# A change to a kernel

A Trainium2 kernel in raw Bass for eight cores. Each change is traced through the code before it is run; then its result is given, and at the end why.

## The inputs

From the reference program:

~~~python
D_MODEL = 1024
BATCH = 1
SEQ = 1024
DEPTH = 1
CHUNK = 64
RMS_EPS = 1e-6
LN_EPS = 1e-5
D_FF = 2816
DN_HEADS = 8
DN_DK = 128
DN_DV = 128
DN_CONV = 4
DN_QK = DN_HEADS * DN_DK
DN_V = DN_HEADS * DN_DV
GM_GROUPS = 8
GM_WIDTH = 1024
GM_CH = GM_WIDTH // GM_GROUPS
GM_CHUNK = 128
D_IN = 2 * DN_QK + 2 * DN_V + 2 * DN_HEADS + 2 * GM_WIDTH + 2 * D_MODEL
kernel_name = "hybrid_deltanet_gmlp_macaron"
_drawn_inputs = setup_inputs
def setup_inputs(seed: int = 0) -> dict:
    key = jax.random.key(seed)
    ks = iter(jax.random.split(key, 32))
    f32 = jnp.float32
    def dense(shape, fan_in):
        return jax.random.normal(next(ks), shape, f32) * (fan_in ** -0.5)
    def gain(shape):
        return 1.0 + 0.05 * jax.random.normal(next(ks), shape, f32)
    L = DEPTH
    x = jax.random.normal(next(ks), (BATCH, SEQ, D_MODEL), f32)
    ffn1_norm_w = gain((L, D_MODEL))
    ffn1_w_gate = dense((L, D_MODEL, D_FF), D_MODEL)
    ffn1_w_up = dense((L, D_MODEL, D_FF), D_MODEL)
    ffn1_w_down = dense((L, D_FF, D_MODEL), D_FF)
    mix_norm_w = gain((L, D_MODEL))
    w_in = dense((L, D_MODEL, D_IN), D_MODEL)
    dn_conv_w = dense((L, DN_CONV, 2 * DN_QK + DN_V), DN_CONV)
    dn_a_log = jnp.log(jax.random.uniform(next(ks), (L, DN_HEADS), f32, 1.0, 16.0))
    dt = jnp.exp(jax.random.uniform(next(ks), (L, DN_HEADS), f32, np.log(1e-3), np.log(1e-1)))
    dn_dt_bias = dt + jnp.log(-jnp.expm1(-dt))
    dn_out_norm_w = gain((L, DN_DV))
    dn_w_o = dense((L, DN_V, D_MODEL), DN_V)
    sgu_norm_w = gain((L, GM_WIDTH))
    sgu_norm_b = 0.02 * jax.random.normal(next(ks), (L, GM_WIDTH), f32)
    sgu_w_s = 0.5 * dense((L, GM_GROUPS, GM_CHUNK, GM_CHUNK), GM_CHUNK)
    sgu_b = gain((L, GM_GROUPS, GM_CHUNK))
    gmlp_w_o = dense((L, GM_WIDTH, D_MODEL), GM_WIDTH)
    w_out = dense((L, D_MODEL, D_MODEL), D_MODEL)
    ffn2_norm_w = gain((L, D_MODEL))
    ffn2_w_gate = dense((L, D_MODEL, D_FF), D_MODEL)
    ffn2_w_up = dense((L, D_MODEL, D_FF), D_MODEL)
    ffn2_w_down = dense((L, D_FF, D_MODEL), D_FF)
    final_norm_w = gain((D_MODEL,))
    return {"x": x, "ffn1_norm_w": ffn1_norm_w, "ffn1_w_gate": ffn1_w_gate, "ffn1_w_up": ffn1_w_up,
            "ffn1_w_down": ffn1_w_down, "mix_norm_w": mix_norm_w, "w_in": w_in, "dn_conv_w": dn_conv_w,
            "dn_a_log": dn_a_log, "dn_dt_bias": dn_dt_bias, "dn_out_norm_w": dn_out_norm_w,
            "dn_w_o": dn_w_o, "sgu_norm_w": sgu_norm_w, "sgu_norm_b": sgu_norm_b, "sgu_w_s": sgu_w_s,
            "sgu_b": sgu_b, "gmlp_w_o": gmlp_w_o, "w_out": w_out, "ffn2_norm_w": ffn2_norm_w,
            "ffn2_w_gate": ffn2_w_gate, "ffn2_w_up": ffn2_w_up, "ffn2_w_down": ffn2_w_down,
            "final_norm_w": final_norm_w}
def setup_inputs(seed=0):
    import zlib
    import numpy as np
    out = dict(_drawn_inputs(seed))
    spreads = {}
    factors = {'dn_out_norm_w': 3.534,
     'sgu_norm_w': 8.0,
     'sgu_norm_b': 32.94,
     'sgu_b': 3.664,
     'ffn2_norm_w': 3.222}
    for name, (base, spread) in spreads.items():
        noise = np.random.default_rng([zlib.crc32(name.encode()), seed]).standard_normal(out[name].shape)
        drawn = base * np.exp(spread * noise) if base else spread * noise
        out[name] = __import__('jax').numpy.asarray(drawn.astype(out[name].dtype))
    for name, factor in factors.items():
        out[name] = (out[name] * factor).astype(out[name].dtype)
    return out
~~~

## The kernel

This version passes the check below. Parts that the changes do not touch are left out, as marked.

~~~python
import concourse.bass as bass
import numpy as np
from concourse import mybir
from contextlib import ExitStack
P = 128
CORES = 8
SEQ = 1024
OWN = SEQ // CORES
HALVES = 2
HALF = SEQ // HALVES
D = 1024
DT = D // P
# ... lines 13 to 15 left out
HEADS = 8
TAPS = 4
C = 128
NCH = HALF // C
# ... lines 20 to 29 left out
LATE = 3
# ... lines 31 to 39 left out
STAGES = ("G", "tk", "kk", "KS") + tuple(f"{n}{l}" for l in range(1, 5) for n in ("xp", "up")) + (
    "x5", "u5", "x6", "u6", "TR", "Kv")
# ... lines 42 to 44 left out
class Unit:
    def __init__(self, kind, p, i, g, u, slots, kts):
        self.kind, self.p, self.i, self.g, self.u, self.slots, self.kts = kind, p, i, g, u, slots, kts
class Plan:
    def __init__(self):
        self.units, self.kts, self.at = [], [], {}
    def unit(self, kind, p=0, i=0, g=0, kts=()):
        n = len(self.kts)
        x = Unit(kind, p, i, g, len(self.units), list(range(n, n + len(kts))), list(kts))
        self.units.append(x)
        self.kts += [(x, s) for s in range(len(kts))]
        self.at[kind, p, i, g] = x
        return x
def make_plan():
    plan = Plan()
    ffn, kv = [], []
    for p in range(HALVES):
# ... lines 62 to 67 left out
        ffn.append(f)
        names = [("k", h) for h in range(HEADS)]
        names.insert(2, ("ab", 0))
        names += [("v", h) for h in range(HEADS if p == 0 else HEADS - LATE)]
        for kind, after in (("abT", 1), ("cum", 2)) + ((("xs", 1), ("xd", 3)) if p == 0 else ()):
# ... lines 73 to 75 left out
    def blocks(out, kind, n, slots=DT // KPS):
        for b in range(n):
            x = plan.unit(kind, 0, b, 0, [KPS] * slots)
            out += [(x, s) for s in range(slots)]
    def bare(out, kind):
        out += [(plan.unit(kind, 0, b), None) for b in range(NB)]
    mid += [(plan.unit("v", 1, hd, 0, [DT]), 0) for hd in range(HEADS - LATE, HEADS)]
# ... lines 83 to 94 left out
    def paired(out, kind):
        both = [plan.unit(kind, 0, b) for b in range(2)]
        per = DT // KPS // 2
        for part in range(2):
            for x in both:
                for s in range(part * per, part * per + per):
                    x.slots.append(len(plan.kts))
                    x.kts.append(KPS)
                    plan.kts.append((x, s))
                    out.append((x, s))
    paired(tail, "ya")
    paired(tail, "wo")
    paired(tail, "gu2")
    for b in range(2, GU2):
        x = plan.unit("gu2", 0, b, 0, [KPS] * (DT // KPS))
        tail += [(x, s) for s in range(DT // KPS)]
    blocks(tail, "dn2", NB, FT // KPS)
    return plan, ffn, kv, mid, tail
def cost(piece):
    u, s = piece
    return {"k": 4, "v": 4, "gate": 4, "up": 4, "down": 4, "q": 2}.get(u.kind, 1 if s is not None else 0.4)
def spread_over(pieces, chunks, stages, chunk_weights):
    places = [(c, s) for c in chunks for s in STAGES]
    weights = [w * stages.get(s[:2], 1) for w in chunk_weights for s in STAGES]
    out, done, took, reached = {}, 0, 0.0, 0.0
    scale = sum(map(cost, pieces)) / sum(weights)
    for place, w in zip(places, weights):
        reached += w * scale
        n = done
        while n < len(pieces) and (took + cost(pieces[n]) / 2 <= reached or place == places[-1]):
            took += cost(pieces[n])
# ... lines 126 to 138 stand in the diff
    first_wo, first_gu2 = U["wo", 0, 0, 0].slots[0], U["gu2", 0, 0, 0].slots[0]
    ctx = ExitStack()
    with ctx:
        KB = 1024
        here = [(nc.sbuf_base + 63) // 64 * 64]
        def region(size):
            at = here[0]
            here[0] += (size + 31) // 32 * 32
            return at
        def tile(name, shape, dt, at):
            return nc.alloc_sbuf_tensor_at(name, shape, dt, offset=at)
        def new(name, shape, dt=f32):
            return tile(name, shape, dt, region(int(np.prod(shape[1:])) * 4))
        XH_AT, XL_AT, HH_AT, HL_AT, H_AT, K_AT, V_AT = (region(16 * KB) for _ in range(7))
        half = [P, DT, HALF]
        xh, xl = tile("xh", half, f32r, XH_AT), tile("xl", half, f32r, XL_AT)
        hh, hl = tile("hh", half, f32r, HH_AT), tile("hl", half, f32r, HL_AT)
        h = tile("h", half, f32, H_AT)
        kf, vf = tile("kf", half, f32, K_AT), tile("vf", half, f32, V_AT)
        DN_AT = here[0]
        dn = {(n, g): new(f"dn_{n}{g}", [P, HG, w]) for n, w in (
            ("S", P), ("TT", P), ("Tf", 2 * B32), ("X", P), ("D", P), ("AT", P), ("Ktm", P), ("V", P), ("NT", P),
            ("TTc", B32), ("Tc", B32), ("Xc", B32), ("X6", 2 * B32)) for g in range(2)}
        DN_SIZE = here[0] - DN_AT
        bound, blocks = new("bound", [P, P]), new("blocks", [P, 6, B32])
# ... lines 164 to 169 left out
        def tail_tile(name, dt):
            e_at[0] += 4 * KB
            assert e_at[0] <= DN_AT + DN_SIZE
            return tile(name, [P, DT * P], dt, e_at[0] - 4 * KB)
        raws += [tail_tile(f"w_raw{s}", f32) for s in range(RAW_RING, RAW_RING + 2)]
        raws += [tile(f"w_raw{RAW_RING + 2 + j}", [P, DT * P], f32, at) for j, at in enumerate(
# ... lines 176 to 179 left out
        raws += [tile(f"w_raw{len(raws) + j}", [P, DT * P], f32, at + 4 * KB * (j % 4)) for j, at in enumerate(
# ... lines 181 to 199 left out
        for n in range(len(plan.kts)):
            b = raw_buffer(n)
            raw_of.append(b)
            seen[b] = seen.get(b, 0) + 1
            raw_fills.append(2 if b in RAW_YA else seen[b])
            raw_after.append(user.get(b))
# ... lines 206 to 217 left out
        lnb, la, ngb, eg, kd, gl = (new(n, [P, NCH * HEADS]) for n in ("lnb", "la", "ngb", "eg", "kd", "gl"))
# ... lines 219 to 222 left out
        assert here[0] <= nc.sbuf_usable_end, (here[0], nc.sbuf_usable_end)
# ... lines 224 to 255 left out
        bank = {(g, n): aux[2 * g + n][:, :].rearrange("p (h i) -> p h i", h=HG) for g in range(2) for n in range(2)}
# ... lines 257 to 268 left out
        setup, delta_zero, pad, masks_r = sem("setup"), sem("delta_zero"), sem("pad"), sem("masks_r")
# ... lines 270 to 273 left out
        l2 = {n: sem(f"l2_{n}") for n in ("sq", "sum", "ln", "inv", "used")}
        ab = {n: sem(f"ab_{n}") for n in ("z", "act", "dve", "cols", "gv", "gact")}
        ds = {n: sem(f"dn_{n}") for n in (
            "G", "D", "tk", "Kd", "kk", "NT", "L0", "TT", "T", "qk", "AT", "qS", "qd", "tv", "V",
            "KS", "eKS", "Rr", "xp", "X", "up", "x5", "X5", "u5", "T5", "x6", "X6", "u6", "T6", "TR", "vn", "o", "Kv",
# ... lines 279 to 286 left out
        for units in kv:
            for u in units:
                if u.kind in ("k", "v"):
                    conv_index[u] = len(conv_index)
        for u, _s in mid:
# ... lines 292 to 298 left out
        late = {u for u, _s in mid if u in conv_index}
        Q_SILU = conv_index[U["q", 1, 0, 0]]
        def bank_read(u):
# ... lines 302 to 316 left out
            if k == "qs":
                return l2["used"], L2_Q + u.i + 1
# ... lines 319 to 327 left out
        def cols(t, g, c):
            o = (c % NCH) * HEADS + HG * g
            return bc_row(t[:, o:o + HG], P)
        def head_col(t, g, c, hd):
            o = (c % NCH) * HEADS + HG * g + hd
            return t[:, o:o + 1]
        def heads(g):
            return slice(HG * g, HG * g + HG)
        def own_chunk(c):
            return slice((c % NCH) * C, (c % NCH) * C + C)
        LAST = 2 * NCH - 1
        V_LATER = (NCH, LAST)
        lane = slice(LANE_A, LANE_A + HEADS)
        def l2_batch(p, b):
            return [(p * HEADS + hd, hd) for hd in range(HG * b, HG * b + HG)]
        def by_pool(n):
            return plan.kts[n][0].kind in ("k", "ab", "v")
        def lo_done(n):
            return w_ready_pool if by_pool(n) else w_ready, sum(by_pool(m) == by_pool(n) for m in range(n + 1) if not plain(m))
        def hi_done(n):
            return w_hi_done, sum(not plain(m) for m in range(n + 1))
        def released(use):
            n, role = use
            return slot_used(n) if role == "split" or plain(n) else lo_done(n)
        def slot_used(n):
            u, s = plan.kts[n]
            if s == len(u.slots) - 1:
# ... lines 355 to 362 stand in the diff
        h2_flips = {(U["wo", 0, 1, 0], 2): 0, (U["gu2", 0, 0, 0], 1): 1}
        hidden_after = {(U["gu2", 0, b + 1, 0], 3): b for b in range(1, GU2 - 1)}
        hidden_after[U["gu2", 0, 2, 0], 1] = 0
        hidden_after[U["dn2", 0, 0, 0], 3] = GU2 - 1
        def hidden_bank(b):
            return bank[b // 2 % 2, b % 2][:, 0:2, :]
        def split_lead(n):
            return SPLIT_RING - 1 if first_mid <= n < first_wo else SPLIT_RING if n < first_mid else SPLIT_RING_E
        def slot_source(n):
            u, s = plan.kts[n]
            if u.kind == "down":
                t0 = sum(FF_GROUPS[:u.g])
                return w_down1[u.i][:, t0:t0 + u.kts[0], :].rearrange("p k m -> p (k m)")
            t = {"gate": w_gate1, "up": w_up1, "q": w_q, "k": w_k, "v": w_v}.get(u.kind)
            if t is not None:
                return t[u.i].rearrange("p k m -> p (k m)")
            if u.kind == "ab":
                return w_ba.rearrange("p k m -> p (k m)")
            if u.kind in PROJ:
                return w_mix[PROJ.index(u.kind) * NB + u.i, s]
            return {"yb": w_yb, "ya": w_ya, "wo": w_out, "gu2": w_gu2, "dn2": w_dn2}[u.kind][u.i, s]
        def slot_width(n):
            u, s = plan.kts[n]
            if u.kind == "ab":
                return DT * AB
# ... lines 388 to 390 left out
        def _(sp):
# ... lines 392 to 395 left out
            for n in range(1, len(plan.kts)):
                b, before = raw_of[n], raw_after[n]
                if before is not None:
                    sp.wait_ge(*released(before))
                if n == first_tail:
                    sp.wait_ge(acc_done, U["v", 1, HEADS - 1, 0].u + 1)
                if n >= first_gu2 and b >= RAW_RING and before is None:
# ... lines 403 to 417 left out
        def _(pool):
# ... lines 419 to 432 left out
            for n in filter(by_pool, range(len(plan.kts))):
                u = plan.kts[n][0]
                if u is U["ab", 0, 0, 0]:
# ... lines 436 to 442 left out
                for at in range(0, w, BLK // 2):
                    part = slice(at, at + BLK // 2)
                    last = tt(los[b][:, part], raws[r][:, part], his[b][:, part].bitcast(f32), ALU.subtract)
                last.then_inc(w_ready_pool, 1)
                if u is U["k", 0, 3, 0]:
# ... lines 448 to 465 left out
        def _(act):
            A = nc.scalar.activation
            done = [0]
            def splits(through):
                while done[0] <= min(through, len(plan.kts) - 1):
                    n = done[0]
                    done[0] += 1
                    if plain(n):
                        continue
                    w, b, r = slot_width(n), split_of[n], raw_of[n]
                    act.wait_ge(w_loaded[r], 16 * raw_fills[n])
                    for use in split_after[n]:
                        act.wait_ge(*released(use))
                    A(his[b][:, 0:w], raws[r][:, 0:w], ACT.Copy).then_inc(w_hi_done, 1)
            def ahead(n):
                splits(n + split_lead(n))
# ... lines 482 to 485 left out
            def root(i, source, ready=None):
                act.wait_ge(*(ready or (nm["sums"], (i + 1) // 2 + 1)))
                A(col[i][:, 0:NCH], source[:, 0:NCH], ACT.Sqrt, bias=consts[:, 0:1], scale=1.0 / D).then_inc(nm["root"], 1)
# ... lines 489 to 491 left out
            def ffn_piece(u):
                ahead(u.slots[0])
                if u.kind == "gate":
                    act.wait_ge(ff["gate"], ffi(u) + 1)
                    A(gate_s[:, :], gate_s[:, :], ACT.Silu).then_inc(ff["silu"], 1)
                elif u.kind == "up":
                    act.wait_ge(ff["prod"], ffi(u) + 1)
                    A(hh[:, u.i - sum(FF_GROUPS[:u.g]), :], up_s[:, :], ACT.Copy).then_inc(ff["hi"], 1)
                elif u.g == len(FF_GROUPS) - 1:
                    i = 2 * u.p + 1
                    act.wait_ge(ff["down"], dni(u) + 1)
                    A(xh[:, u.i, :], h[:, u.i, :], ACT.Copy, scale=vecs[:, V_NM + u.i:V_NM + u.i + 1]).then_inc(nm["hi"], 1)
                    square(i, u.i)
            def l2_inverse(batch):
                for e, j in batch:
                    act.wait_ge(l2["sum"], e + 1)
                    A(aux[j % HG][:, :], aux[j % HG][:, :], ACT.Ln, bias=consts[:, 2:3]).then_inc(l2["ln"], 1)
                for e, j in batch:
                    act.wait_ge(l2["ln"], e + 1)
                    A(aux[j % HG][:, :], aux[j % HG][:, :], ACT.Exp, scale=-0.5).then_inc(l2["inv"], 1)
            def l2_square(e, t, w):
                act.wait_ge(cv["silu"], conv_index[w] + 1)
                if e >= 2:
                    act.wait_ge(l2["sum"], e - 1)
                A((gate_s, up_s)[e % 2][:, :], t, ACT.Square).then_inc(l2["sq"], 1)
            def beta_decay(p):
                act.wait_ge(ab["z"], p + 1)
                A(ab_y[0:AB, :], ab_z[0:AB, :], ACT.Copy).then_inc(ab["act"], 1)
                A(ab_t[0:AB, :], ab_z[0:AB, :], ACT.Abs, bias=vecs[0:AB, V_DT:V_DT + 1]).then_inc(ab["act"], 1)
                A(a_rate[lane, 0:1], vecs[lane, V_AL:V_AL + 1], ACT.Exp).then_inc(ab["act"], 1)
                act.wait_ge(ab["act"], 5 * p + 2)
                A(ab_t[0:AB, :], ab_t[0:AB, :], ACT.Exp, scale=-1.0).then_inc(ab["act"], 1)
                act.wait_ge(ab["act"], 5 * p + 4)
                A(ab_t[0:AB, :], ab_t[0:AB, :], ACT.Ln, bias=consts[0:AB, 4:5]).then_inc(ab["act"], 1)
            def kv_pieces(p):
                for u in kv[p]:
                    at = u.kind, u.i
                    a = acc[u.u % NACC]
                    if at == ("k", 1):
                        root(2 * p + 1, aux[0])
                    if u.kind == "ab":
                        broadcast(2 * p + 1, aux[0])
                    if u.kind == "xs":
                        root(2, a, (acc_done, u.u + 1))
                    if u.kind == "xd":
                        broadcast(2, a, (acc_done, u.u + 1))
                    if u.kind == "cum":
                        act.wait_ge(ab["gv"], 2 * p + 2)
                        A(eg[:, :], a[:, 0:NCH * HEADS], ACT.Exp).then_inc(ab["gact"], 1)
                        A(gl[:, :], a[:, NCH * HEADS:2 * NCH * HEADS], ACT.Exp).then_inc(ab["gact"], 1)
                        A(kd[:, :], kd[:, :], ACT.Exp).then_inc(ab["gact"], 1)
# ... lines 543 to 555 stand in the diff
                        act.wait_ge(cv["done"], conv_index[w] + 1)
                        t = {"k": kf, "v": vf}[w.kind][:, w.i, :]
                        A(t, t, ACT.Silu).then_inc(cv["silu"], 1)
                        if w.kind == "k" and w.i < HG:
                            l2_square(p * HEADS + w.i, kf[:, w.i, :], w)
                    if u.kind == "k" and u.i >= HG + 2:
                        l2_square(p * HEADS + u.i - 2, kf[:, u.i - 2, :], U["k", p, u.i - 2, 0])
                    if at == ("k", 3):
                        beta_decay(p)
                    if at == ("k", 5):
                        l2_inverse(l2_batch(p, 0))
                    if at == ("v", 4 - 2 * p):
                        l2_inverse(l2_batch(p, 1))
                        if p:
                            for k in range(DT):
                                A(xn[:, k, 0:XN], h[:, k, HALF - XN:HALF], ACT.Copy, scale=vecs[:, V_NM + k:V_NM + k + 1])\
                                    .then_inc(pr["xn"], 1)
            def stage(c, s):
                for g in range(2):
                    B = lambda n: dn[n, g][:, :, :]
                    if s == "G":
                        act.wait_ge(ds["G"], dv(c, g))
                        if c:
                            act.wait_ge(ds["NT"], dv(c - 1, g))
                        for hd in range(HG):
                            last = A(dn["D", g][:, hd, :], bank[g, 1][:, hd, :], ACT.Exp, bias=head_col(ngb, g, c, hd))
# ... lines 582 to 605 left out
                    elif s == "x6":
                        act.wait_ge(ds["x6"], dv(c, g))
# ... lines 608 to 615 left out
            def mid_piece(u, s):
                if s is not None:
                    ahead(u.slots[s])
                    if s < len(u.slots) - 1:
                        return
                rc = col[3][:, NCH - 1:NCH]
                o = slice(BLK * u.i, BLK * u.i + BLK)
                if u.kind in PROJ:
                    act.wait_ge(acc_done, u.u + 1)
                    dst = {"gv": gv, "gu": gu, "go": go, "ga": ga, "gb": gb}[u.kind]
                    f = {"gv": ACT.Gelu, "gu": ACT.Gelu, "go": ACT.Silu}.get(u.kind, ACT.Sigmoid)
# ... lines 627 to 630 left out
                elif u.kind == "q" and u.i % HG == HG - 1:
# ... lines 632 to 636 left out
                    A(q_sq[b][:, :], t, ACT.Square).then_inc(l2["sq"], 1)
                elif u.kind == "qs" and u.i == NB - 1:
                    for b in range(NB):
                        t = acc[U["qs", 0, b, 0].u % NACC]
                        act.wait_ge(acc_done, U["qs", 0, b, 0].u + 1)
                        A(t[:, :], t[:, :], ACT.Ln, bias=consts[:, 2:3]).then_inc(l2["ln"], 1)
                    for b in range(NB):
                        t = acc[U["qs", 0, b, 0].u % NACC]
                        act.wait_ge(l2["ln"], L2_Q + b + 1)
                        A(t[:, :], t[:, :], ACT.Exp, scale=-0.5, bias=consts[:, 3:4]).then_inc(l2["inv"], 1)
# ... lines 647 to 659 left out
            splits(0)
# ... lines 661 to 663 left out
            for k in range(DT):
# ... lines 665 to 667 left out
                splits(START_SPLITS[k])
            splits(3)
            for u in ffn[0]:
                if u.u == 0:
                    root(0, aux[0])
                    ahead(u.slots[0])
                    broadcast(0, aux[0])
                ffn_piece(u)
            kv_pieces(0)
            for c in range(NCH):
                for s in STAGES:
                    stage(c, s)
                    for u, _s in fill[c, s]:
                        ffn_piece(u)
            kv_pieces(1)
            for c in range(NCH, 2 * NCH):
                for s in STAGES:
                    stage(c, s)
                    for u, part in fill[c, s]:
# ... lines 687 to 704 left out
            def tail_piece(u, s):
                ahead(u.slots[s])
                last = s == len(u.slots) - 1
# ... lines 708 to 749 left out
        def _(dve):
# ... lines 751 to 753 left out
            def splits(through):
                while done[0] <= min(through, len(plan.kts) - 1):
                    n = done[0]
                    done[0] += 1
                    if plain(n) or by_pool(n):
                        continue
                    w, b, r = slot_width(n), split_of[n], raw_of[n]
                    dve.wait_ge(*hi_done(n))
                    TT(los[b][:, 0:w], raws[r][:, 0:w], his[b][:, 0:w].bitcast(f32), sub).then_inc(w_ready, 1)
            def ahead(n):
                splits(n + split_lead(n))
# ... lines 765 to 776 left out
            def inverse(i):
                dve.wait_ge(nm["root"], i + 1)
                nc.vector.reciprocal(col[i][:, 0:NCH], col[i][:, 0:NCH]).then_inc(nm["inv"], 1)
                dve.wait_ge(nm["inv"], i + 1)
                TT(total[:, :].rearrange("p (c i) -> p c i", c=NCH), bc_mid(ident[:, :], NCH), bc_row(col[i][:, 0:NCH], P), mult)\
# ... lines 782 to 789 left out
            def ffn_piece(u):
                hidden_low()
                a = acc[u.u % NACC]
                i = 2 * u.p
                if u.kind == "gate":
                    if u.i == 0:
                        dve.wait_ge(nm["rstd"], i + 1)
                    dve.wait_ge(acc_done, u.u + 1)
                    TT(gate_s[:, :], a[:, :], rstd[0][:, :], mult).then_inc(ff["gate"], 1)
                elif u.kind == "up":
                    dve.wait_ge(acc_done, u.u + 1)
                    if ffi(u):
                        dve.wait_ge(ff["ready"], ffi(u))
                    TT(up_s[:, :], a[:, :], rstd[0][:, :], mult).then_inc(ff["up"], 1)
                    dve.wait_ge(ff["up"], ffi(u) + 1)
                    dve.wait_ge(ff["silu"], ffi(u) + 1)
                    TT(up_s[:, :], gate_s[:, :], up_s[:, :], mult).then_inc(ff["prod"], 1)
                    hidden.append(u)
                else:
                    last = u.g == len(FF_GROUPS) - 1
                    if last and u.i == 0:
                        zero_total(i + 1)
                    dve.wait_ge(acc_done, u.u + 1)
                    STT(h[:, u.i, :], a[:, :], 0.5, h[:, u.i, :], mult, add).then_inc(ff["down"], 1)
                    if last:
                        dve.wait_ge(ff["down"], dni(u) + 1)
                        low(i + 1, u.i, V_NM)
                        add_square(i + 1, u.i)
                ahead(u.slots[0])
# ... lines 819 to 823 left out
            def conv(u):
                row = {"q": 0, "k": HEADS, "v": 2 * HEADS}[u.kind] + u.i
                a = acc[u.u % NACC]
                n = HALF - (OWN0 if u.kind == "q" else 0)
                dst = {"k": kf, "v": vf, "q": qf}[u.kind][:, u.i, :]
                kept = None if u.kind == "q" else halo[:, row - HEADS, 0:TAPS - 1]
                dve.wait_ge(acc_done, u.u + 1)
                if conv_index[u]:
                    dve.wait_ge(cv["done"], conv_index[u])
                src = conv_late if u in late else conv_in
                if u.kind == "q":
                    TT(src[:, 0:XN], a[:, 0:XN], rstd[1][:, HALF - XN:], mult).then_inc(cv["in"], 1)
                else:
                    if u.p:
                        dve.wait_ge(pad, 2 + row - HEADS + 1)
                        TT(src[:, 0:TAPS - 1], kept, ones[:, 0:TAPS - 1], mult).then_inc(pad, 1)
                    else:
                        TT(kept, a[:, n - TAPS + 1:n], rstd[1][:, n - TAPS + 1:n], mult).then_inc(pad, 1)
                    TT(src[:, TAPS - 1:TAPS - 1 + n], a[:, :], rstd[1][:, :], mult).then_inc(cv["in"], 1)
                    if u.p:
                        dve.wait_ge(pad, 2 + 2 * HEADS + row - HEADS + 1)
                dve.wait_ge(cv["in"], conv_index[u] + 1)
                tap = V_CW + row * TAPS
                part = a[:, 0:n]
                step(TS(part, src[:, TAPS - 1:TAPS - 1 + n], vecs[:, tap + TAPS - 1:tap + TAPS], None, mult))
                for j in range(TAPS - 2, 0, -1):
                    step(STT(part, src[:, j:j + n], vecs[:, tap + j:tap + j + 1], part, mult, add))
                STT(dst, src[:, 0:n], vecs[:, tap:tap + 1], part, mult, add).then_inc(cv["done"], 1)
            def l2_scale(batch, t):
                for e, j in batch:
                    dve.wait_ge(l2["inv"], e + 1)
                    TT(t(j), t(j), aux[j % HG][:, :], mult).then_inc(l2["used"], 1)
            def kv_pieces(p):
                if p == 0:
                    nc.vector.memset(conv_in[:, 0:TAPS - 1], 0.0).then_inc(pad, 1)
                    nc.vector.memset(la[:, :], 0.0).then_inc(pad, 1)
                    dve.wait_ge(pad, 2)
                for u in kv[p]:
                    at = u.kind, u.i
                    a = acc[u.u % NACC]
                    if at == ("k", 1):
                        inverse(2 * p + 1)
                    if u.kind == "xs":
                        inverse(2)
                    if u.kind == "abT":
                        dve.wait_ge(acc_done, u.u + 1)
                        t = a[:, 0:NCH * AB].rearrange("p (c x) -> p c x", c=NCH)
                        for dst, lanes in ((lnb, slice(0, HEADS)), (la, lane)):
                            nc.vector.tensor_copy(dst[:, :].rearrange("p (c h) -> p c h", c=NCH), t[:, :, lanes])\
                                .then_inc(ab["cols"], 1)
                    if u.kind == "cum":
                        dve.wait_ge(acc_done, u.u + 1)
                        dve.wait_ge(ab["cols"], 2 * p + 2)
                        TT(ngb[:, :], lnb[:, :], a[:, 0:NCH * HEADS], sub).then_inc(ab["gv"], 1)
                        dve.wait_ge(ab["gv"], 2 * p + 1)
                        TT(kd[:, :], a[:, NCH * HEADS:2 * NCH * HEADS], ngb[:, :], add).then_inc(ab["gv"], 1)
# ... lines 880 to 894 stand in the diff
                        dve.wait_ge(ab["act"], 5 * p + 5)
                        TS(ab_y[lane, :], ab_z[lane, :], vecs[lane, V_DT:V_DT + 1], 0.0, add, ALU.max).then_inc(ab["dve"], 1)
                        TS(ab_y[0:HEADS, :], ab_z[0:HEADS, :], 0.0, None, ALU.min).then_inc(ab["dve"], 1)
                        dve.wait_ge(ab["dve"], 5 * p + 1)
                        TT(ab_y[lane, :], ab_y[lane, :], ab_t[lane, :], add).then_inc(ab["dve"], 1)
                        dve.wait_ge(ab["dve"], 5 * p + 2)
                        TT(ab_y[0:HEADS, :], ab_y[0:HEADS, :], ab_t[0:HEADS, :], sub).then_inc(ab["dve"], 1)
                        dve.wait_ge(ab["dve"], 5 * p + 3)
# ... lines 903 to 909 stand in the diff
            def flat(t):
                return t[:, :, :].rearrange("p h i -> p (h i)")
            def stage(c, s):
                both = [(g, lambda n, g=g: dn[n, g][:, :, :]) for g in range(2)]
                if s == "tk":
                    if c % NCH == 0:
                        dve.wait_ge(ab["gact"], 3 * (c // NCH) + 3)
                        last_v = HEADS - 1 - (LATE if c else 0)
                        dve.wait_ge(cv["done"], conv_index[U["v", c // NCH, last_v, 0]] + 1)
                        if c == 0:
                            dve.wait_ge(pad, 2 + 2 * HEADS)
                    for g, B in both:
                        dve.wait_ge(ds["tk"], dv(c, g))
                        TT(B("Ktm"), bank[g, 0], cols(kd, g, c), mult).then_inc(ds["Kd"], 1)
                elif s == "kk":
                    for g, B in both:
                        dve.wait_ge(ds["D"], dv(c, g))
                        dve.wait_ge(ds["kk"], dv(c, g))
                        TT(B("NT"), bank[g, 1], B("D"), mult).then_inc(ds["NT"], 1)
                    if c == LAST:
                        for g, B in both:
                            dve.wait_ge(ds["qk"], g + 1)
                            TT(B("AT"), bank[g, 0], B("D"), mult).then_inc(ds["AT"], 1)
                    for g, B in both:
                        dve.wait_ge(ds["NT"], dv(c, g))
# ... lines 935 to 952 left out
                elif s == "x6":
# ... lines 954 to 978 left out
            def mid_piece(u, s):
                if u in late:
                    conv(u)
                if s is not None:
                    ahead(u.slots[s])
                    if s < len(u.slots) - 1:
# ... lines 985 to 988 left out
                if u.kind == "qs" and u.i == NB - 1:
                    for b in range(NB):
                        t = qf[:, heads(b), :].rearrange("p h i -> p (h i)")
                        dve.wait_ge(l2["inv"], L2_Q + b + 1)
                        TT(t, t, acc[U["qs", 0, b, 0].u % NACC][:, :], mult).then_inc(l2["used"], 1)
# ... lines 994 to 1028 left out
            splits(0)
            for k in range(DT):
                low(0, k, V_N1)
            for k in range(DT):
                add_square(0, k, first_sq[k % 2])
                splits(START_SPLITS[k])
            dve.wait_ge(cst_in, 80)
            for u in ffn[0]:
                if u.u == 0:
                    inverse(0)
                    splits(3)
                ffn_piece(u)
# ... lines 1041 to 1045 left out
            for c in range(NCH):
                for s in STAGES:
                    stage(c, s)
                    for u, _s in fill[c, s]:
                        ffn_piece(u)
            hidden_low()
            kv_pieces(1)
            for c in range(NCH, 2 * NCH):
                for s in STAGES:
                    stage(c, s)
                    for u, part in fill[c, s]:
# ... lines 1057 to 1082 left out
            def tail_piece(u, s):
                ahead(u.slots[s])
                last = s == len(u.slots) - 1
# ... lines 1086 to 1135 left out
        def _(pe):
            MM = nc.tensor.matmul
            def bank_free(u):
                if u.u >= NACC:
                    pe.wait_ge(*bank_read(plan.units[u.u - NACC]))
            def features(u, a, z_, ready=None):
                n = u.slots[0]
# ... lines 1143 to 1150 left out
                for k in range(kt):
                    if ready is not None:
# ... lines 1153 to 1157 left out
            def positions(u, s, a, z_, ready=None):
                n = u.slots[s]
# ... lines 1160 to 1165 left out
                for j in range(KPS):
                    k = s * KPS + j
                    if ready is not None:
                        for rs, rv in ready(k):
                            pe.wait_ge(rs, rv)
                    first, end = k == 0, s == len(u.slots) - 1 and j == KPS - 1
# ... lines 1172 to 1174 left out
                last.then_inc(acc_done if s == len(u.slots) - 1 else w_used, 1)
            def query(u):
                n = u.slots[0]
# ... lines 1178 to 1185 left out
            def plain_positions(u, s, a, ready=None):
                n = u.slots[s]
# ... lines 1188 to 1191 left out
                for j in range(KPS):
                    k = s * KPS + j
                    if ready is not None:
                        pe.wait_ge(*ready(k))
                    end = s == len(u.slots) - 1 and j == KPS - 1
                    last = MM(acc[u.u % NACC][:, :], a(k), w[:, j, :], start=k == 0, stop=end)
                last.then_inc(acc_done if s == len(u.slots) - 1 else w_used, 1)
            def carry():
                pe.sem_inc(carrier, 1)
            def sums(i, t, unit_done=None):
                pe.wait_ge(nm["added"], DT * i + DT)
                for c in range(NCH):
                    last = MM(t[:, c:c + 1], total[:, c * P:c * P + P], ones[:, 0:1], start=True, stop=True)
                last.then_inc(nm["sums"] if unit_done is None else unit_done, 1)
            def spread(i, t, unit_done=None):
                pe.wait_ge(nm["diag"], i + 1)
                MM(t[:, :], ones[:, :], total[:, :], start=True, stop=True)\
                    .then_inc(nm["bc"] if unit_done is None else unit_done, 1)
            def ffn_piece(u):
                if u.kind in ("gate", "up"):
                    features(u, xh, xl, ready=(nm["ready"], DT * 2 * u.p) if u.kind == "gate" and u.i == 0 else None)
                    if u.u in (1, 2):
                        (sums if u.u == 1 else spread)(0, aux[0])
                else:
                    t0 = u.p * FT + sum(FF_GROUPS[:u.g])
                    features(u, hh, hl, ready=(ff["ready"], t0) if u.i == 0 else None)
            def l2_sum(e, j):
                pe.wait_ge(l2["sq"], e + 1)
                MM(aux[j % HG][:, :], ones[:, :], (gate_s, up_s)[e % 2][:, :], start=True, stop=True).then_inc(l2["sum"], 1)
            def kv_pieces(p):
                if p:
                    pe.wait_ge(ds["S"], 2 * NCH)
                for u in kv[p]:
                    at = u.kind, u.i
                    a = acc[u.u % NACC]
                    if u.slots:
                        features(u, xh, xl, ready=(nm["ready"], DT * (2 * p + 1)) if at == ("k", 0) else None)
                    else:
                        bank_free(u)
                    if at == ("k", 0):
                        sums(2 * p + 1, aux[0])
                    if at == ("k", 1):
                        spread(2 * p + 1, aux[0])
                    if u.kind == "k" and 2 <= u.i < 2 + HG:
                        if u.i == 2:
                            pe.wait_ge(nm["rstd"], 2 * p + 1 + 1)
                        l2_sum(*l2_batch(p, 0)[u.i - 2])
                    if u.kind == "abT":
                        pe.wait_ge(ab["dve"], 5 * p + 5)
                        for c in range(NCH):
                            last = nc.tensor.transpose(a[:, AB * c:AB * c + AB], ab_y[0:AB, c * P:c * P + P],
                                                       ident[0:AB, 0:AB])
                        last.then_inc(acc_done, 1)
                    if u.kind == "cum":
                        pe.wait_ge(ab["cols"], 2 * p + 2)
                        for j, t in enumerate((upper, ones)):
                            o = j * NCH * HEADS
                            last = MM(a[:, o:o + NCH * HEADS], t[:, :], la[:, :], start=True, stop=True)
                        last.then_inc(acc_done, 1)
                    if at in (("v", 1), ("v", 3 - p)):
                        for j in (0, 1) if u.i == 1 else (2, 3):
                            pe.wait_ge(l2["used"], p * HEADS + j + 1)
                            l2_sum(*l2_batch(p, 1)[j])
                    if u.kind == "xs":
                        sums(2, a, acc_done)
                    if u.kind == "xd":
                        spread(2, a, acc_done)
            def values(c, g):
                for hd in range(HG):
                    last = nc.tensor.transpose(bank[g, 1][:, hd, :], vf[:, HG * g + hd, own_chunk(c)], ident[:, :])
                last.then_inc(ds["tv"], 1)
            def stage(c, s):
                t = own_chunk(c)
                k_ = lambda g, hd: kf[:, HG * g + hd, t]
                if s == "G" and c % NCH == 0:
                    pe.wait_ge(l2["used"], HEADS * (c // NCH + 1))
                    pe.wait_ge(delta_zero, 6)
                    pe.wait_ge(masks_r, 2)
                if s == ("u5" if c in V_LATER else "KS") and c % NCH == 0:
                    pe.wait_ge(cv["silu"], conv_index[U["v", c // NCH, HEADS - 1, 0]] + 1)
                for g in range(2):
                    B = lambda n: dn[n, g]
                    if s == "G":
                        MM(bank[g, 1], ident_r[:, :], bc_mid(bound_r[:, :], HG), start=True, stop=False)
                        for hd in range(HG):
                            last = MM(bank[g, 1][:, hd, :], head_col(la, g, c, hd).to_broadcast([P, P]), upper[:, :],
                                      start=False, stop=hd == HG - 1)
                        last.then_inc(ds["G"], 1)
                    elif s == "tk":
                        if c:
                            pe.wait_ge(ds["S"], dv(c - 1, g))
                        for hd in range(HG):
                            last = nc.tensor.transpose(bank[g, 0][:, hd, :], k_(g, hd), ident[:, :])
                        last.then_inc(ds["tk"], 1)
                    elif s == "kk":
                        pe.wait_ge(ds["D"], dv(c, g))
                        for hd in range(HG):
                            last = MM(bank[g, 1][:, hd, :], k_(g, hd), k_(g, hd), start=True, stop=True)
                        last.then_inc(ds["kk"], 1)
                        if c == LAST:
                            pe.wait_ge(l2["used"], L2_Q + NB)
                            pe.wait_ge(ds["Kd"], dv(c, g))
                            for hd in range(HG):
                                last = MM(bank[g, 0][:, hd, :], k_(g, hd), qf[:, HG * g + hd, :], start=True, stop=True)
# ... lines 1296 to 1353 left out
                    elif s == "x6":
# ... lines 1355 to 1361 left out
                        last.then_inc(ds["x6"], 1)
# ... lines 1363 to 1388 left out
            def mid_piece(u, s):
# ... lines 1390 to 1396 left out
                elif u.kind == "qs":
                    bank_free(u)
                    pe.wait_ge(l2["sq"], L2_Q + u.i + 1)
# ... lines 1400 to 1432 left out
                for j in range(2):
                    last = nc.tensor.transpose(hidden_bank(b)[:, j, :], hid[b % 2][:, j * P:j * P + P], ident[:, :])
                last.then_inc(tl["hidT"], 1)
            def tail_piece(u, s):
                if (u, s) in hidden_after:
                    hidden_flip(hidden_after[u, s])
                first = u.i == 0
                if u.kind == "ya":
                    plain_positions(u, s, lambda k: of[:, k, :], ready=(lambda k: (tl["of"], k // HG + 1)) if first else None)
                elif u.kind == "wo":
                    plain_positions(u, s, lambda k: mf[:, k, :], ready=(lambda k: (tl["mf"], k // HG + 1)) if first else None)
                elif u.kind == "gu2":
                    positions(u, s, lambda k: x2h[:, k, :], lambda k: x2l[:, k, :],
                              ready=(lambda k: [(tl["x2l"], k + 1)]) if first else None)
                else:
                    positions(u, s, lambda k: hh2[:, k, :], lambda k: hl2[:, k, :],
                              ready=(lambda k: [(tl["hl"], k // 2 + 1)]) if first else None)
                if (u, s) in o_flips:
                    flip(on, 0, o_flips[u, s], tl["on"], tl["oT"])
                if (u, s) in m_flips:
                    flip(gb, 1, m_flips[u, s], tl["m"], tl["mT"])
                if (u, s) in h2_flips:
                    flip(h2, 0, h2_flips[u, s], tl["h2"], tl["h2T"])
            pe.wait_ge(setup, 6)
            for u in ffn[0]:
# ... lines 1458 to 1470 stand in the diff
                for s in STAGES:
                    stage(c, s)
                    for u, part in fill[c, s]:
                        if (u, part) != mid[0]:
                            mid_piece(u, part)
            for u, part in kept[:-1]:
                mid_piece(u, part)
            flip(on, 0, 0, tl["on"], tl["oT"])
            mid_piece(*kept[-1])
            for u, s in tail:
                tail_piece(u, s)
def _masks():
    i = np.arange(P)
    later = (i[None, :] >= i[:, None]).astype(np.float32)
    bound = np.where(later > 0, 0.0, -1e30).astype(np.float32)
    r, c = (i % B32)[:, None], np.arange(B32)[None, :]
    def level(l):
        return (r >> (l + 1) == c >> (l + 1)) & ((r >> l) & 1 == 1) & ((c >> l) & 1 == 0)
    up = (r >> 1 == c >> 1) & (r & 1 == 0) & (c & 1 == 1)
    blocks = np.concatenate([(r == c)] + [up] + [level(l) for l in range(1, 5)], axis=1).astype(np.float32)
    blocks = np.pad(blocks, ((0, 0), (0, 2 * P - blocks.shape[1]))).reshape(P, 2, P)
    return np.ascontiguousarray(np.concatenate([np.stack([np.eye(P, dtype=np.float32), later, bound], axis=1), blocks],
                                               axis=1))
def _tiles(w):
    k, n = w.shape
# ... lines 1496 to 1500 left out
def kernel(**inputs):
# ... lines 1502 to 1506 left out
    for at, name in ((V_N1, "ffn1_norm_w"), (V_NM, "mix_norm_w"), (V_N2, "ffn2_norm_w")):
        vec[:, at:at + DT] = col(a[name][0])
# ... lines 1509 to 1546 left out
~~~

## The check

Each version is built for the chip and then run in the instruction-level simulator with its race detector on. The run must end, and the outputs must be finite and agree with the reference within bounds. A version can fail by a data race, a semaphore race, a deadlock, NaN or inf, wrong values, a read of memory that it has not written, or a refusal by the build. The simulator fills memory that was never written with NaN and refuses most reads of bytes that still belong to an earlier tile.

## Change 1, to the kernel above

~~~diff
--- before.py
+++ after.py
@@ -126,13 +126,25 @@
             n += 1
         out[place], done = pieces[done:n], n
     return out
+def beside_chunks(units):
+    out, n = {}, 0
+    for c in range(NCH):
+        for s in STAGES:
+            if c == 0:
+                take = {"G": 2, "tk": 0, "x6": 0}.get(s, 1)
+            else:
+                take = 0 if s == "G" else 1
+            out[c, s] = [(u, 0) for u in units[n:n + take]]
+            n += take
+    assert n == len(units)
+    return out
 def build(nc, x, vec, cst, w_gate1, w_up1, w_down1, w_q, w_k, w_v, w_ba, w_mix, w_yb, w_ya, w_out, w_gu2, w_dn2,
           w_s, rows, out):
     f32, f32r = mybir.dt.float32, mybir.dt.float32r
     ALU, ACT = mybir.AluOpType, mybir.ActivationFunctionType
     AX = mybir.AxisListType
     plan, ffn, kv, mid, tail = make_plan()
-    fill = spread_over([(u, 0) for u in ffn[1]], range(NCH), {}, [1] * NCH)
+    fill = beside_chunks(ffn[1])
     fill.update(spread_over(mid[:-KEPT], range(NCH, 2 * NCH), SLOW, CHUNK_WEIGHTS))
     U, kept = plan.at, mid[-KEPT:]
     first_mid, first_tail = mid[0][0].slots[0], tail[0][0].slots[0]
@@ -355,8 +367,10 @@
                 return acc_done, u.u + 1
             return w_used, sum(t < len(v.slots) - 1 for v, t in plan.kts[:n + 1])
         def evacuated(p, u):
-            if u.kind == "k" and u.i < 2:
+            if (u.kind == "k" and u.i < 2) or (p == 0 and u.kind == "v" and u.i == HEADS - 2):
                 return []
+            if p == 0 and u.kind == "v" and u.i == HEADS - 1:
+                return [U["v", 0, HEADS - 2, 0], u]
             return [U["k", p, 0, 0], U["k", p, 1, 0], u] if u.kind == "ab" else [u]
         o_flips = {(U["ya", 0, 0, 0], 0): 1}
         m_flips = {(U["ya", 0, 1, 0], 2): 0, (U["wo", 0, 0, 0], 1): 1}
@@ -543,13 +557,13 @@
                     if at == ("v", 2 - p):
                         for hd in (HG + 2, HG + 3):
                             l2_square(p * HEADS + hd, kf[:, hd, :], U["k", p, hd, 0])
-                    if u.slots:
-                        ahead(u.slots[0])
                     if p == 0 and at == ("v", HEADS - 1):
                         act.wait_ge(acc_done, u.u + 1)
                         for k in range(DT):
                             act.wait_ge(x_in[1][k // (DT // 2)], 16)
                             A(xh[:, k, :], h[:, k, :], ACT.Copy, scale=vecs[:, V_N1 + k:V_N1 + k + 1]).then_inc(nm["hi"], 1)
+                    if u.slots:
+                        ahead(u.slots[0])
                     for w in evacuated(p, u):
                         if w not in conv_index:
                             continue
@@ -880,15 +894,19 @@
                     if u.kind == "ab":
                         dve.wait_ge(nm["rstd"], 2 * p + 1 + 1)
                     if at == ("v", HEADS - 1) and p == 0:
+                        conv(U["v", 0, HEADS - 2, 0])
                         for k in range(DT):
                             low(2, k, V_N1)
-                    for w in evacuated(p, u):
+                        splits(u.slots[0] + split_lead(u.slots[0]) - 1)
+                        l2_scale(l2_batch(p, 1), lambda j: kf[:, j, :])
+                        conv(u)
+                    for w in evacuated(p, u) if p or at != ("v", HEADS - 1) else []:
                         if w.kind == "ab":
                             dve.wait_ge(acc_done, w.u + 1)
                             TT(ab_z[0:AB, :], acc[w.u % NACC][0:AB, :], rstd[1][0:AB, :], mult).then_inc(ab["z"], 1)
                         elif w in conv_index:
                             conv(w)
-                    if u.slots:
+                    if u.slots and (p or at != ("v", HEADS - 2)):
                         ahead(u.slots[0])
                     if at == ("k", 5):
                         dve.wait_ge(ab["z"], p + 1)
@@ -903,7 +921,7 @@
                         TS(ab_y[lane, :], ab_y[lane, :], a_rate[lane, 0:1], -1.0, mult, mult).then_inc(ab["dve"], 1)
                     if at == ("k", 7):
                         l2_scale(l2_batch(p, 0), lambda j: kf[:, j, :])
-                    if at == ("v", 6 if p == 0 else HEADS - LATE - 1):
+                    if p and at == ("v", HEADS - LATE - 1):
                         l2_scale(l2_batch(p, 1), lambda j: kf[:, j, :])
             def block_mask(n, part=slice(0, P)):
                 return blocks[part, n, :].unsqueeze(1).to_broadcast([part.stop - part.start, HG, B32])
@@ -1458,13 +1476,13 @@
                 ffn_piece(u)
             pe.wait_ge(cst_in, 80)
             kv_pieces(0)
-            ffn_piece(ffn[1][0])
+            for u, _s in fill[0, "G"]:
+                ffn_piece(u)
             for c in range(NCH):
                 for s in STAGES:
                     stage(c, s)
-                    for u, _s in fill[c, s]:
-                        if u is not ffn[1][0]:
-                            ffn_piece(u)
+                    for u, _s in fill[c, s] if (c, s) != (0, "G") else []:
+                        ffn_piece(u)
             kv_pieces(1)
             mid_piece(*mid[0])
             for c in range(NCH, 2 * NCH):
~~~

### Trace

1. The diff, in order.
 - `beside_chunks(units)` is new. It fixes how many half-1 FFN units follow each stage of chunks 0..3, with an assert on the total.
 - `fill = beside_chunks(ffn[1])` replaces the cost spread. It is read by PE, Act and DVE.
 - `evacuated`: for p=0, v6 gives `[]` and v7 gives `[v6, v7]`.
 - Act, kv: `ahead(u.slots[0])` moves behind the copies into `xh` at v7.
 - DVE, kv: at p=0, v6 converts nothing and skips `ahead`. v7 runs conv(v6), low(2,k), splits, l2_scale of batch 1, conv(v7), ahead. This touches `acc` banks, conv_in, xl, los, kf and aux.
 - The l2_scale at v6 goes away. For p=1 it stays at `HEADS - LATE - 1` = 4.
 - PE: all of `fill[0, "G"]` (two units) now goes in front of stage (0,G).

2. Does the assert hold? STAGES has 4+8+6 = 18 entries. Chunk 0 takes 2 at G, 0 at tk, 0 at x6 and 1 at each of the other 15, so 17. Chunks 1..3 take 17 each. The sum is 68. The FFN has D_FF/128 = 22 feature tiles, so 44 gate and up units, plus 8 down units per group. `hh` has 8 slots, so 22 tiles need at least three groups, and three give 44+24 = 68. FF_GROUPS is on a left-out line. Three is the smallest count that fits `hh`, and it matches exactly.

3. Do all engines see the same piece order? Act and DVE run stage(c,s) and then fill[c,s]. PE does the same except for (0,G), where gate0 and up0 come first and `if (c, s) != (0, "G") else []` prevents a repeat. Every unit is issued once on each engine, in plan order, so thresholds of `acc_done` such as u.u+1 stay in step.

4. Can PE stall at gate0 and up0 before G, while Act waits for `ds["G"]`? gate0 has slot v7+1 and up0 has v7+2. Act's last split before stage G is `ahead(v7)`, through v7+SPLIT_RING; DVE's last one reaches the same slot. That suffices if SPLIT_RING is at least 2. Its value is left out, though `splits(3)` before unit 0 reaches slot 3, three slots ahead. Their xh and xl come from nm["ready"], produced at v7. With four acc banks (aux holds the other four) gate0 needs v4's bank and up0 needs v5's, both converted in their own pieces. PE waits for neither gate_s nor silu here. It goes on to G, whose `l2["used"] >= 8` comes from DVE's v7 piece. There is no cycle.

5. Is v6's bank overwritten before the delayed conv? A unit four later is gate1, at v7+3 in the plan, issued at (0,kk). Its bank_free waits for the read of v6. The printed part of bank_read omits the k/v branch; conv's last read ends in `cv["done"]`. DVE makes that increment without needing gate1. v7 itself needs only the bank of a unit four earlier, before v6. Up1 waits for v7, and gate2 waits for gate0, read by DVE after G.

6. Act at v6 and v7. At v6: `ahead(v6)` does hi splits through v6+lead = v7+lead-1, which waits for PE's use of v6 and for a raw fill. That fill's earlier user is at most v5+lead: its low half is Pool's if it belongs to a v unit, and otherwise DVE already split it at v5. At v7: `act.wait_ge(acc_done, v7+1)`, eight copies, then ahead, then Silu of v6 and v7. PE's v7 needs hi and lo halves from earlier Act splits and from Pool, not from Act's v7 piece. So the wait is met.

7. DVE at v7. conv(v6) waits for acc_done of v6 and for `cv["done"]` of v5. low(2,k) waits on Act copies, which do not wait for conv any more than before: the Silu of v6 comes after the copies. Had Silu(v6) stayed ahead of them, no cycle would arise either, as conv(v6) precedes low. `splits(v7 + lead - 1)` needs hi halves that Act made at v6, so it does not need Act's moved ahead. The final `ahead(v7)` needs hi of v7+lead, which Act issues after its copies and before the Silus. No loop closes.

8. Are los or raw buffers written too early, because DVE's order changed? Each lo split waits `hi_done(n)`, and the hi split had waited for every use in `split_after[n]`. The done[0] counter keeps slot order, so w_ready counts stay as lo_done computes them. Skipping ahead at v6 only delays a split; SP is held longer but v7's raw data is already consumed.

9. Is xh or xl changed while PE still reads it for v7? Act's copies follow acc_done of v7; Trainium's TensorE page says matmuls complete in program order, so v6's reads are over too. DVE's low follows nm["hi"], which follows the same wait.

10. l2_scale later: aux[0..3] hold the inverse roots of batch 1 from Act's v4 piece. Which write could now come between? kv has no later aux writer: `sums(1)` and `spread(1)` were at k0 and k1, and xs and xd use acc. Stage G writes bank[g,1], i.e. aux[1] and aux[3], after `pe.wait_ge(l2["used"], 8)`. tk and kk follow on PE. kf is read by PE only behind that wait; Act's squares of heads 4..7 precede the inv values that l2_scale waits for. The count of used is still 4 from k7 and 4 here. Batch 1's sums wait only for values 1..4.

11. conv in series: `dve.wait_ge(cv["done"], conv_index[u])` orders conv_in reuse between v6 and v7. conv_index increases v6, v7, and Act's Silus take the same order, so `cv["silu"]` at KS means both. Pad increments for p=0 keep their total of 2+16. tk's wait for cv done of v7 covers v6.

12. FFN dependencies under the new spacing. Last up of a group in one stage, down0 in a later one: PE's down0 waits ff["ready"] for the last tile, which DVE makes in hidden_low at the start of its own down0. DVE reaches that after stage(c,s), whose PE matmuls are issued before PE's down0. So it is met. Gate and up in different stages: DVE's up waits ff["silu"] from Act's earlier gate piece. For hh reuse, Act writes after prod, after acc_done of the next group's up, behind all downs on PE. gate_s at gate0 was last read by l2_sum, earlier on PE than acc_done of gate0.

13. End of the fill: chunk 3 places the last down at Kv. DVE's down7 then feeds nm["ready"] for kv_pieces(1), and PE's wait `ds["S"], 8` precedes aux[0]'s use. DVE's `hidden_low()` finds nothing pending. For p=1, evacuated and ahead take the old paths, since v6 with p=1 is not in kv and the new branches test p.

14. Weighing. No cycle, early overwrite or count mismatch appears. What remains open is left out: FF_GROUPS (three needed), SPLIT_RING (two or more needed) and the k/v branch of bank_read. The riskiest new access is the delayed read of aux by l2_scale against stage G's write, closed by `pe.wait_ge(l2["used"], HEADS * (c // NCH + 1))`; next is v6's bank against gate1, closed by bank_free. The forecast is a pass.

Verdict before the run: it passes the check (chance of passing: 88 in 100).

### Result

The version passed the check. It also gave the right result on a Trainium2 chip.

## Why change 1 passed

A near version failed with a data race:

~~~text
PsumBankConflict: PSUM bank conflict (core 0): PE WRITE(aux1) and the earlier DVE READ(aux1) both use PSUM bank 5, partitions 0-31, and nothing orders them: the earlier instruction is DVE instruction #340 and engine PE is only synchronized with DVE instructions through #337.
Prior Instruction I-3612 : DVE TensorTensor wait:S[l2_inv]>=6 out=[dt.float32@kf_54_set+2560:[[4096, 128], [1, 512]]] in=[dt.float32@kf_54_set+2560:[[4096, 128], [1, 512]], dt.float32@aux1_set:[[512, 128], [1, 512]]] op=AluOpType.mult  update:S[l2_used]++1
[cut]
~~~

From that version to this one:

~~~diff
--- before.py
+++ after.py
@@ -1282,7 +1282,6 @@
                 t = own_chunk(c)
                 k_ = lambda g, hd: kf[:, HG * g + hd, t]
-                if s == "tk" and c % NCH == 0:
+                if s == "G" and c % NCH == 0:
                     pe.wait_ge(l2["used"], HEADS * (c // NCH + 1))
-                if s == "G" and c % NCH == 0:
                     pe.wait_ge(delta_zero, 6)
                     pe.wait_ge(masks_r, 2)
@@ -1478,11 +1477,11 @@
             pe.wait_ge(cst_in, 80)
             kv_pieces(0)
-            ffn_piece(ffn[1][0])
+            for u, _s in fill[0, "G"]:
+                ffn_piece(u)
             for c in range(NCH):
                 for s in STAGES:
                     stage(c, s)
-                    for u, _s in fill[c, s]:
-                        if u is not ffn[1][0]:
-                            ffn_piece(u)
+                    for u, _s in fill[c, s] if (c, s) != (0, "G") else []:
+                        ffn_piece(u)
             kv_pieces(1)
             mid_piece(*mid[0])
~~~

The easiest place to break is aux[1]. `l2_scale(l2_batch(p, 1), ...)` now runs in DVE's v7 piece, after `low(2, k, V_N1)` and the splits. The low halves that let PE start half 1 therefore no longer imply that aux has been read.

Stage G writes `bank[g, 1]`, which is aux[1] and aux[3]. In the passing version `if s == "G" and c % NCH == 0:` leads to `pe.wait_ge(l2["used"], HEADS * (c // NCH + 1))`. That is 8 at chunk 0: 4 scalings at k7 and 4 at v7.

The near version made that wait only at `"tk"`, one stage after G's writes. Its message names DVE #340, with `S[l2_inv]>=6` and kf offset 2560 = 5 x 512. That is head 5 reading aux1, and PE was synchronized only through #337. The PE instruction is cut; it is likely G's first matmul, into aux[1].

The PSUM page gives the rule: TensorE and VectorE must not touch one bank and quadrant at once, so a semaphore must separate them. Program order on PE says nothing about DVE.

The rest holds too: the piece counts sum to 68, gate1 waits for v6's bank, and Act's copies precede its wait for v6's conv.

The trace in hindsight. The forecast was right. Step 10 decided it: it named the delayed aux reads, G's writes to aux[1] and aux[3], and the wait for 8 that the near version lacked at G. Steps 2, 4, 5, 6, 8 and 9 rested partly on left-out lines: FF_GROUPS, SPLIT_RING, the k/v branch of `bank_read`, the ring tables, and the body of `low`. The pass settles that the assert holds and that the simulator finds no cycle. The message's bank 5 for aux1 fits four acc banks in front of aux. The chip run gave the right result.

To carry over. When a read of a PSUM bank moves later on one engine, find the next access to that bank, read or write, on another engine. Check that its wait covers this read and stands before the first such access, not one stage after it.
